# A change to a kernel

A Trainium2 kernel in raw Bass. Each change is traced through the code before it is run; then its result is given, and at the end why.

## The inputs

From the reference program:

~~~python
D_MODEL = 1024
BATCH = 1
SEQ = 512
DEPTH = 1
GRID_W = 64
CTX_LEN = 256
SSD_EXPAND = 2
D_INNER = SSD_EXPAND * D_MODEL
SSD_HEADDIM = 64
SSD_HEADS = D_INNER // SSD_HEADDIM
SSD_GROUPS = 4
SSD_STATE = 128
SSD_CONV = 5
SSD_CHUNK = 128
D_BC = SSD_GROUPS * SSD_STATE
D_XBC = D_INNER + 2 * D_BC
POOL_WINDOWS = (2, 4, 8, 16)
POOL_WIDTH = D_MODEL
POOL_GROUPS = len(POOL_WINDOWS)
POOL_GROUP_DIM = POOL_WIDTH // POOL_GROUPS
IN_SPLITS = (D_INNER, D_INNER + D_XBC, D_INNER + D_XBC + 2 * SSD_HEADS,
             D_INNER + D_XBC + 2 * SSD_HEADS + POOL_WIDTH)
IN_COLS = IN_SPLITS[-1] + 2 * D_MODEL
MOE_GROUPS = 4
MOE_EXPERTS_PER_GROUP = 8
MOE_EXPERTS = MOE_GROUPS * MOE_EXPERTS_PER_GROUP
MOE_TOP_K = 2
D_EXPERT = 512
MOE_BLOCK = 256
DEEPNORM_ALPHA = (2.0 * DEPTH) ** 0.25
DEEPNORM_BETA = (8.0 * DEPTH) ** -0.25
NORM_EPS = 1e-5
HEAD_DIM = 64
ATTN_HEADS = 8
ATTN_WIDTH = ATTN_HEADS * HEAD_DIM
ROPE_DIM = HEAD_DIM // 4
ROPE_THETA = 500000.0
HG_HEADS = 4
def setup_inputs(seed=0):
    out = dict(first_inputs(seed))
    for name, value in second_inputs(seed + 1).items():
        if name != "x":
            out[name + "_2"] = value
    return out
def setup_inputs(seed=0):
    import zlib
    import numpy as np
    out = dict(_drawn_inputs(seed))
    spreads = {}
    factors = {'ctx': 3.192,
     'conv_b': 4.468,
     'd_skip': 3.529,
     'b_router_group': 4.961,
     'b_router_expert': 6.749,
     'ffn1_norm_2': 5.463,
     'mix_norm_2': 3.493,
     'q_norm_2': 8.0,
     'k_norm_2': 8.0,
     'hg_out_norm_2': 7.486,
     'ffn2_norm_2': 7.761}
    for name, (base, spread) in spreads.items():
        noise = np.random.default_rng([zlib.crc32(name.encode()), seed]).standard_normal(out[name].shape)
        drawn = base * np.exp(spread * noise) if base else spread * noise
        out[name] = __import__('jax').numpy.asarray(drawn.astype(out[name].dtype))
    for name, factor in factors.items():
        out[name] = (out[name] * factor).astype(out[name].dtype)
    return out
~~~

## The kernel

This version passes the check below. Parts that the changes do not touch are left out, as marked.

~~~python
from contextlib import ExitStack
import numpy as np
import concourse.bass as bass
from concourse import mybir
F32 = mybir.dt.float32
FR = mybir.dt.float32r
I32 = mybir.dt.int32
U32 = mybir.dt.uint32
ALU = mybir.AluOpType
ACT = mybir.ActivationFunctionType
AX = mybir.AxisListType
ALPHA = 2.0 ** 0.25
# ... lines 13 to 22 left out
_n = 0
for _name, _w in (("b_ada", 48), ("b_gate", 16), ("conv_w", 120), ("conv_b", 24), ("ssd_g", 16),
                  ("pool_scale", 8), ("ln1_g", 8), ("ln1_b", 8), ("ln2_g", 8), ("ln2_b", 8),
                  ("n1", 8), ("nm", 8), ("n2", 8), ("qn", 1), ("kn", 1), ("lb0", 4), ("lb1", 4),
                  ("hn", 1), ("cc", 16)):
    PC[_name] = _n
    _n += _w
NPC = _n
PR_DTB, PR_ALOG, PR_SKIP, PR_RB = 0, 64, 128, 160
NPR = 196
KM = {}
_n = 0
for _name in ("ident", "ones", "o1024", "o2048", "hb", "o128", "triU", "triL", "sU", "sL", "mF", "mB", "psw",
              "iota"):
    KM[_name] = _n
    _n += 128
KM["iotag"] = _n
_n += 32
KM["tok"] = _n
_n += 8
KM["aid"] = _n
_n += 8
KM["slot"] = _n
# ... lines 46 to 51 stand in the diff
NKM = _n
class Signal:
    def __init__(self, sem, counted, step=1):
        self.sem, self.counted, self.step = sem, counted, step
        self.n, self.at = 0, {}
    def next(self, key=None):
        self.n += self.step
        if key is not None:
            self.at[key] = self.n
        return self.sem, self.step
    def mark(self, key):
        self.at[key] = self.n
    def when(self, key):
        return self.sem, self.counted.get(key, 1)
# ... lines 66 to 70 left out
    def wait_ge(self, sem, value):
        if value > self.passed.get(sem.name, 0):
            self.e.wait_ge(sem, value)
            self.passed[sem.name] = value
# ... lines 75 to 78 left out
        self.of = {}
# ... lines 80 to 83 left out
        self.of[key] = i
        return self.banks[i]
    def give(self, key, signal, done):
        self.free.append((self.of[key], signal, done))
    def __getitem__(self, key):
        return self.banks[self.counted.get(key, 0)]
def resolve(I, key):
# ... lines 91 to 99 stand in the diff
        return w[:, 4 * key[2]:4 * key[2] + 4, c * 256:(c + 1) * 256]
    if name == "pm":
        return w[c][:, 2 * key[2]:2 * key[2] + 2, :]
    if name in ("pw", "wdt", "wr"):
        return w[:, c:c + 4, :] if name == "pw" else w[:, :, :]
    k0 = key[2] if len(key) > 2 else 0
    k1 = min(k0 + 1024, w.shape[2])
# ... lines 107 to 112 left out
        self.slot, self.before, self.half, self.half_before = [], [], [], []
# ... lines 114 to 116 left out
        self.split, self.at, self.limit = 0, 0, len(self.keys)
        for e, (what, key, _kind) in enumerate(events):
# ... lines 119 to 159 left out
        self.pe_out, self.dve_out, self.act_out = pe_out, dve_out, act_out
# ... lines 161 to 163 left out
        self.n, self.key, self.hi, self.lo = n, key, hi, lo
class Weights:
    def __init__(self, nc, I, source, slots, halves, events, loads, w_hi, w_lo, pe_out):
        self.nc, self.I, self.source, self.slots, self.halves = nc, I, source, slots, halves
# ... lines 168 to 170 left out
    def raw(self, slot, shape):
        w = shape[1] * shape[2]
        return self.slots[slot][:, 0:w].rearrange("p (a b) -> p a b", a=shape[1])
    def take(self, pe, *key, kind="split"):
# ... lines 175 to 177 left out
        slot, half = (self.plan.slot[n], self.plan.half[n]) if self.plan.keys else (0, 0)
        shape = resolve(self.I, key).shape
        w = shape[1] * shape[2]
        if kind == "raw":
            pe.wait_ge(*self.loads[slot].when(n))
            return Tile(n, key, self.raw(slot, shape), None)
        pe.wait_ge(*self.w_lo.when(n))
        return Tile(n, key, *(self.halves[:, half, j, 0:w].rearrange("p (a b) -> p a b", a=shape[1]) for j in range(2)))
# ... lines 186 to 199 left out
    def load(self, sp, end):
        plan = self.plan
        while self.loaded < min(end, len(plan.keys)):
# ... lines 203 to 209 left out
            self.nc.sync.dma_start(self.raw(slot, source.shape), source).then_inc(*self.loads[slot].next(n))
# ... lines 211 to 215 left out
    def views(self, n):
        shape = resolve(self.I, self.plan.keys[n][0]).shape
        w = shape[1] * shape[2]
# ... lines 219 to 226 left out
    def hi(self, act, *key, taken=False):
        while self.hi_made < self.end(key, taken):
# ... lines 229 to 236 left out
            self.nc.scalar.activation(hi, raw, ACT.Copy).then_inc(*self.w_hi.next(n))
# ... lines 238 to 246 left out
def build(nc, I, outT, counted):
# ... lines 248 to 251 left out
    with ctx:
# ... lines 253 to 257 left out
        psum = Banks([ctx.enter_context(nc.psum_tensor(f"bank{i}", [128, 512], F32)) for i in range(8)],
                     counted.get("banks", {}))
        pe, dve, act, pool, sp = (Engine(e) for e in (nc.tensor, nc.vector, nc.scalar, nc.gpsimd, nc.sync))
        pe_out, dve_out, act_out, pool_out = (signal(n) for n in ("pe_out", "dve_out", "act_out", "pool_out"))
# ... lines 262 to 275 left out
        at = [0]
        def place(name, shape, dt=F32, off=None):
            w = 1
            for x in shape[1:]:
                w *= x
            o_ = at[0] if off is None else off
# ... lines 282 to 284 left out
            assert o_ + w <= WORDS, (name, o_ + w)
            return nc.alloc_sbuf_tensor_at(name, shape, dt, offset=base + 4 * o_)
        cur = [0]
        def here(name, shape, dt=F32):
            w = 1
            for x in shape[1:]:
                w *= x
            t_ = place(name, shape, dt, off=cur[0])
            cur[0] += (w + 7) // 8 * 8
            return t_
# ... lines 295 to 304 left out
        km = place("km", [128, NKM])
# ... lines 306 to 310 left out
        sm = place("sm", [128, 80])
# ... lines 312 to 318 left out
        TMP = [place(f"tmp{i}", [128, 512]) for i in range(6)]
# ... lines 320 to 349 left out
        CBT = here("CBT", [128, 512])
        XC = here("XC", [128, 2, 512])
        Bc = here("Bc", [128, 2, 128])
        ST = [here(f"ST{d}", [128, 512]) for d in range(2)]
# ... lines 354 to 359 stand in the diff
        TQ = [TMP[4], TMP[5]]
        ZB = [SQ2, RA]
        phase(W1)
        ACC = here("ACC", [128, 8, 512])
# ... lines 364 to 389 left out
        more = here("more", [128, NMORE, 1024])
# ... lines 391 to 421 left out
        def rc(*shape):
            w = 1
            for x in shape:
# ... lines 425 to 428 left out
            if len(shape) == 2:
                return v.rearrange("p (a b) -> p a b", a=shape[0])
            if len(shape) == 3:
                return v.rearrange("p (a b c) -> p a b c", a=shape[0], b=shape[1])
# ... lines 433 to 436 left out
        X, Y_, Q, R1, BL = rc(4, 2), rc(4, 2), rc(4, 2), rc(4, 2), rc(4, 2)
        PRD = rc(4, 2, 32)
        LE = rc(NOV, 32)
        SBA = rc(8, 128)
# ... lines 441 to 447 stand in the diff
        lw = sm[:, 16:40]
        dc = sm[:, 40:48]
        mm, transpose = nc.tensor.matmul, nc.tensor.transpose
        activation = nc.scalar.activation
        tensor_tensor, tensor_scalar = nc.vector.tensor_tensor, nc.vector.tensor_scalar
        scalar_tensor_tensor = nc.vector.scalar_tensor_tensor
        def K(name, w=128, p=128):
            return km[0:p, KM[name]:KM[name] + w]
        def C(name, i, w=1):
            return pc[:, PC[name] + i:PC[name] + i + w]
        def bc(ap, n):
            return ap.unsqueeze(2).to_broadcast([ap.shape[0], ap.shape[1], n])
# ... lines 460 to 463 left out
        def cols(i, n=1):
            return slice(i * 128, (i + n) * 128)
        ring = Weights(nc, I, lambda k: resolve(I, k),
                       [raw[:, i, :] for i in range(NRAW)] + [early[:, i, :] for i in range(NMORE)]
                       + [more[:, i, :] for i in range(NMORE)], HLB, counted.get("tiles", []),
                       w_load + w_early + w_more, w_hi, w_lo, pe_out)
        def prod(bank, parts, start=True, stop=True, ready=None):
# ... lines 471 to 478 left out
        def feature(bank, w, xh, xl, k0=0, n=8, **kw):
            return prod(bank, [(w.hi[:, k, :], w.lo[:, k, :], xh[:, k0 + k, :], xl[:, k0 + k, :]) for k in range(n)],
                        **kw)
        def pe_modulation(blocks):
            turns = psum.take(pe, ("turned", blocks[0]))
            mrow = TMP[0] if blocks[0] == 0 else FB[0]
            def turned(b):
                pe.wait_ge(*act_out.when(("mrow", b)))
# ... lines 487 to 502 stand in the diff
                        yield
                if b > blocks[0]:
                    turned(b - 1)
                psum.give(("mrow", b), act_out, ("mrow", b))
# ... lines 507 to 509 left out
        def pe_fill():
# ... lines 511 to 519 left out
            for c in range(4):
                ws = [ring.take(pe, "wu", c, a) for a in range(2)]
                for i in range(4):
                    bank = psum.take(pe, ("wu", c, i))
                    prod(bank[:, 0:256], [(HTh[:, k, cols(i)], HTl[:, k, cols(i)], ws[k // 4].hi[:, k % 4, :],
# ... lines 525 to 532 left out
        def pe_turn(key, srcs, signal, ready=None):
# ... lines 534 to 536 left out
            for j, src in enumerate(srcs):
                ins = transpose(bank[:, cols(j)], src, K("ident"))
            ins.then_inc(*pe_out.next(key))
            psum.give(key, signal, key)
        def pe_gate(g):
            for j in range(4):
# ... lines 543 to 545 left out
                for c in range(4):
                    ins = transpose(bank[:, cols(c)], Y[:, c, cols(j)], K("ident"))
# ... lines 548 to 563 left out
        def pe_scan(gap):
# ... lines 565 to 577 left out
            for i in range(6):
                ins = transpose(bank[:, i * 64:(i + 1) * 64], CA[0][0:64, cols(i)], K("ident", 64, 64))
# ... lines 580 to 587 left out
            for i in range(4):
                mm(v1[:, i, 0:32], K("triU"), aa[:, i, 0:32], start=True, stop=True)
                mm(v1[:, i, 32:64], K("triL"), aa[:, i, 32:64], start=True, stop=True)
                mm(v2[:, i, :], K("ones"), aa[:, i, :], start=True, stop=True)
            v3 = b2[:, 256:384].rearrange("p (t h) -> p t h", t=2)
            mm(v3[:, 0, 0:32], K("sL"), aa[:, 4, 0:32], start=True, stop=False)
            mm(v3[:, 0, 0:32], K("ones"), aa[:, 5, 0:32], start=False, stop=True)
            mm(v3[:, 1, 0:32], K("sL"), aa[:, 5, 0:32], start=True, stop=True)
            mm(v3[:, 0, 32:64], K("sU"), aa[:, 4, 32:64], start=True, stop=True)
            mm(v3[:, 1, 32:64], K("sU"), aa[:, 5, 32:64], start=True, stop=False)
            mm(v3[:, 1, 32:64], K("ones"), aa[:, 4, 32:64], start=False, stop=True).then_inc(*pe_out.next("acs"))
# ... lines 599 to 603 left out
            for i in range(4):
                ins = transpose(bank[0:64, cols(i)], acs[:, i, :], K("ident"))
            ins.then_inc(*pe_out.next("ats"))
            psum.give("ats", dve_out, "ats")
            def place_chunk(kind, xc):
                ca = CA[PLACE[xc]]
                done = act_out.when(("conv", xc))
                if kind != "c":
                    pe_turn(("turn", xc), [ca[:, cols(c)] for c in range(4)], act_out, done)
                    pe_turn(("turnc", xc), [ca[:, 514 + c * 128:642 + c * 128] for c in range(2)], dve_out)
            gating = iter(())
            for g in range(4):
# ... lines 616 to 637 left out
                for c in range(4):
                    ins = mm(bank[:, cols(c)], BT[:, cols(c)], CTt[:, cols(c)], start=True, stop=True)
# ... lines 640 to 653 left out
                for step in range(4):
                    cs_ = (step, 3 - step)
                    for d in range(2):
# ... lines 657 to 661 left out
                        mm(bank[:, :], CTt[:, cols(cs_[d])], ST[d][:, :], start=True, stop=True).then_inc(
# ... lines 663 to 677 left out
                for h in range(8):
# ... lines 679 to 686 left out
                    for c in range(4):
                        for d in range(2):
                            ins = mm(bank[:, c * 64:(c + 1) * 64], E4[h % 2][d][:, cols(c)], XD[h % 2][:, d, c, :],
# ... lines 690 to 695 left out
        def pe_statistics(i):
            bank = psum.take(pe, ("square", i))
            def sums():
                for j in range(4):
                    pe.wait_ge(*dve_out.when(("square", i, j)))
                    mm(bank[:, :], K("o1024"), TMP[2 + j % 2][:, :], start=(j == 0), stop=(j == 3)).then_inc(
# ... lines 702 to 704 left out
        def pe_norm(i):
            bank = psum.take(pe, ("mean", i))
            pe.wait_ge(*dve_out.when(("mean", i)))
            mm(bank[:, :], K("o1024"), SQ[:, :], start=True, stop=True).then_inc(*pe_out.next(("mean", i)))
# ... lines 709 to 713 left out
        def pe_branches(gating):
            pe_out.mark("scan")
            for n in range(2):
# ... lines 717 to 725 left out
                if n == 0:
# ... lines 727 to 730 left out
                    mm(bank[:, :], K("o2048"), SQ[:, :], start=True, stop=True).then_inc(*pe_out.next("yzsum"))
# ... lines 732 to 864 left out
        def pe_combine():
            for k in range(8):
                bank = psum.take(pe, ("yl", k))
                pe.wait_ge(*dve_out.when(("yl", 3)))
                for i in range(4):
                    ins = transpose(bank[:, cols(i)], YL[:, i, cols(k)], K("ident"))
# ... lines 871 to 910 left out
        def pe_qk():
            for n in range(10):
# ... lines 913 to 918 left out
                if 0 <= n - 1 < 8:
# ... lines 920 to 922 left out
                    mm(bank[:, :], K("hb"), TMP[m % 2][:, :], start=True, stop=True).then_inc(*pe_out.next(("qksum", m)))
                    psum.give(("qksum", m), act_out, ("ln", "qk", m))
                    psum.give(("qk", m), dve_out, ("qkn", m))
                if 0 <= n - 2 < 8:
# ... lines 927 to 929 left out
                    mm(bank[:, :], K("psw"), TMP[2 + m % 2][:, :], start=True, stop=True).then_inc(
# ... lines 931 to 933 left out
        def pe_vi():
            for nm in ("w2v", "w2i"):
                for c in range(2):
                    ws = [ring.take(pe, nm, c, a) for a in range(2)]
                    for i in range(4):
                        bank = psum.take(pe, (nm, c, i))
                        prod(bank[:, 0:256], [(HTh[:, k, cols(i)], HTl[:, k, cols(i)], ws[k // 4].hi[:, k % 4, :],
# ... lines 941 to 948 left out
        def pe_recurrence():
            for h in range(4):
# ... lines 951 to 971 left out
                for c in range(4):
                    ins = mm(bank[:, cols(c)], KD[:, cols(c)], QD[:, cols(c)], start=True, stop=True)
                ins.then_inc(*pe_out.next(("att", h)))
                psum.give(("att", h), dve_out, ("att", h))
                pe_turn(("kwt", h), [KW[:, cols(c)] for c in range(4)], act_out, dve_out.when(("kw", h)))
# ... lines 977 to 979 left out
                for c in range(8):
                    pp = slice(64 * (c % 2), 64 * (c % 2) + 64)
                    mm(b4[c % 2][:, cols(c // 2)], KWT[pp, c // 2, :], HV[pp, c // 2, cols(h)], start=True,
# ... lines 983 to 988 left out
                for c in range(4):
                    for j in range(2):
                        cj = 2 * c + j
                        cs = slice(cj * 64, (cj + 1) * 64)
                        pe.wait_ge(*dve_out.when(("carried", h, cj)))
                        mm(bank[:, cs], HV[:, c, cols(h)], ATT[:, cs], start=True, stop=False)
# ... lines 995 to 999 left out
                mm(bank[:, :], K("o128"), REC, start=True, stop=True).then_inc(*pe_out.next(("recsum", h)))
# ... lines 1001 to 1003 left out
        def pe_mix(squares):
# ... lines 1005 to 1008 left out
            turns = [pe_qk(), pe_vi()]
            for i in range(10):
                next(turns[0])
                if i in (2, 5):
                    next(turns[1])
                    next(turns[1])
            for _v in turns[1]:
                pass
            rec = pe_recurrence()
            for n in range(34):
                if n < 32:
                    h, qt = n // 4, n % 4
                    ps = slice(64 * (h % 2), 64 * (h % 2) + 64)
# ... lines 1022 to 1024 left out
                    mm(bank[:, 0:nk], QT[ps, h // 2, cols(qt)], KT[ps, h // 2, 0:nk], start=True, stop=True).then_inc(
                        *pe_out.next(("s", n)))
                    psum.give(("s", n), dve_out, ("s", n))
                if 0 <= n - 1 < 32:
# ... lines 1029 to 1032 left out
                    for k in range(m % 4 + 1):
                        ins = transpose(bank[:, cols(k)], PB[m % 3][:, cols(k)], K("ident"))
                    ins.then_inc(*pe_out.next(("pt", m)))
                    psum.give(("pt", m), act_out, ("pt", m))
                if 0 <= n - 2:
                    m = n - 2
                    h, qt = m // 4, m % 4
                    ps = slice(64 * (h % 2), 64 * (h % 2) + 64)
# ... lines 1041 to 1044 left out
                    for k in range(qt + 1):
                        ins = mm(bo[ps, cols(qt)], VV[:, k, h * 64:(h + 1) * 64], PT[m % 2][:, k, :],
# ... lines 1047 to 1064 left out
        def act_modulation(blocks):
            mrow = TMP[0] if blocks[0] == 0 else FB[0]
            for b in blocks:
# ... lines 1068 to 1070 left out
                if blocks[0]:
                    ring.hi(act, "wada", b, 3)
                act.wait_ge(*pe_out.when(("mrow", b, 3)))
                if b > blocks[0]:
# ... lines 1075 to 1081 stand in the diff
                act.wait_ge(*pe_out.when(key))
                act.wait_ge(*spilled[i].now())
                activation(FB[i][:, 0:w], psum[key][:, 0:w], ACT.Copy).then_inc(*act_out.next(key))
                act.wait_ge(*act_out.now())
# ... lines 1086 to 1101 left out
        def act_gate(g):
            for j in range(4):
# ... lines 1104 to 1110 left out
                activation(ZB[j % 2][:, :], ZB[j % 2][:, :], ACT.Silu).then_inc(*act_out.next(("zs", q)))
                act.wait_ge(*pool_out.when(("sq", q)))
                activation(YZT[j % 2][:, :], YZT[j % 2][:, :], ACT.Copy, scale=C("ssd_g", q)).then_inc(
# ... lines 1114 to 1117 left out
            for d in range(2):
                act.wait_ge(*dve_out.when(("seg", g, h, d)))
                activation(E4[h % 2][d][:, :], E4[h % 2][d][:, :], ACT.Exp).then_inc(*act_out.next(("dec", g, h, d)))
        def act_start():
# ... lines 1122 to 1128 stand in the diff
            for _m in act_modulation(range(4)):
                pass
            for k in range(8):
                act.wait_ge(*dve_out.when(("xm", k)))
                activation(HTh[:, k, :], XT[:, k, :], ACT.Copy).then_inc(*act_out.next(("ht", k)))
            ring.hi(act, "back", 0)
            for k in range(8):
                act.wait_ge(*dve_out.when(("cm", k)))
                activation(HCh[:, k, :], CTX[:, k, :], ACT.Copy).then_inc(*act_out.next(("hc", k)))
            act.wait_ge(*dve_out.when("pad"))
        def act_scan(gap):
# ... lines 1140 to 1142 left out
            activation(CA[0][0:64, 0:512], psum["dt"][0:64, :], ACT.Copy).then_inc(*act_out.next("dt"))
            act.wait_ge(*pe_out.when("dtc"))
            activation(CA[0][0:64, 512:768], psum["dtc"][0:64, 0:256], ACT.Copy).then_inc(*act_out.next("dtc"))
# ... lines 1146 to 1153 left out
            activation(sm[:, 0:64], pr[:, PR_ALOG:PR_ALOG + 64], ACT.Exp).then_inc(*act_out.next("alog"))
# ... lines 1155 to 1164 left out
            activation(ats[:, 0, :], psum["ats"][0:64, :], ACT.Copy).then_inc(*act_out.next("ats"))
            activation(oneh[:, :, 0], K("ident", 64, 64), ACT.Copy).then_inc(*act_out.next("oneh"))
            def place_chunk(g, kind, xc):
# ... lines 1168 to 1175 left out
                dst = XS[:, :, cols(q)] if kind == "x" else Bt[:, :, :]
                activation(dst, psum[("turn", xc)][:, :].rearrange("p (t n) -> p t n", t=4), ACT.Copy).then_inc(
# ... lines 1178 to 1180 left out
            for g in range(4):
                made = None
                for kind, xc in ORDER[g]:
# ... lines 1184 to 1188 left out
                    activation(CB[i][:, 2:514], psum[("conv", xc)][:, :], ACT.Copy).then_inc(*act_out.next(("in", xc)))
                    n = 512
                    if kind != "c":
                        n = 770
                        act.wait_ge(*pe_out.when(("convc", xc)))
                        activation(CB[i][:, 516:772], psum[("convc", xc)][:, 0:256], ACT.Copy).then_inc(
                            *act_out.next(("inc", xc)))
                    act.wait_ge(*dve_out.when(("tap", xc)))
                    activation(CA[i][:, 0:n], CA[i][:, 0:n], ACT.Silu).then_inc(*act_out.next(("conv", xc)))
# ... lines 1198 to 1205 left out
                activation(CBT[:, :], psum[("cb", g)][:, :], ACT.Copy).then_inc(*act_out.next(("cb", g)))
# ... lines 1207 to 1209 left out
                for d in range(2):
                    act.wait_ge(*pe_out.when(("state", g, d)))
                    activation(ST[d][:, :], psum[("state", g, d)][:, :], ACT.Copy).then_inc(
# ... lines 1213 to 1223 left out
        def act_rsqrt(key, out, bank, eps):
            activation(out, bank, ACT.Ln, bias=K(eps, 1)).then_inc(*act_out.next(("ln", *key)))
# ... lines 1226 to 1235 left out
        def act_branches(gating):
# ... lines 1237 to 1241 left out
            def u_hi(g):
                for m in range(2):
# ... lines 1244 to 1247 left out
                    activation(UU[g % 2][0][:, 2 * m:2 * m + 2, :], TMP[i][:, :].rearrange("p (a b) -> p a b", a=2),
                               ACT.Copy).then_inc(*act_out.next(("u", g, m)))
            for n in range(2):
                if n:
                    act.wait_ge(*pe_out.when("yzsum"))
                for k in range(8):
# ... lines 1254 to 1257 left out
                    activation(YH[:, k, :], TMP[i][:, :], ACT.Copy).then_inc(*act_out.next(("yh", n, k)))
                for c in range(8):
                    ring.hi(act, "wa", c, 1024 * n)
                    if n == 0:
                        act.wait_ge(*pe_out.when(("wa", 0, c)))
                        activation(ACC[:, c, :], psum[("wa", 0, c)][:, :], ACT.Copy).then_inc(
# ... lines 1264 to 1274 left out
            for s_ in range(5):
                if s_ < 4:
                    g = s_
                    ring.hi(act, "pm", g, 1, taken=True)
                    for j in range(2):
# ... lines 1280 to 1282 left out
                        activation(DD[g % 2][0][:, j, :], psum[("pm", g, j)][:, :], ACT.Copy).then_inc(
# ... lines 1284 to 1287 left out
                if s_:
# ... lines 1289 to 1291 left out
                    for m in range(2):
# ... lines 1293 to 1296 left out
                        activation(TMP[4 + m][:, :], psum[("pw", g, m)][:, :], ACT.Copy,
                                   scale=C("pool_scale", k)).then_inc(*act_out.next(("pw", g, m)))
                        act.wait_ge(*act_out.now())
                        activation(YPh[:, k, :], TMP[4 + m][:, :], ACT.Copy).then_inc(*act_out.next(("yp", k)))
                    if g % 2:
                        ring.hi(act, "pw", 2 * g - 2)
            for c in range(8):
                for half, name in enumerate(("ga", "gp")):
                    i = FETCH[(name, c)]
                    act.wait_ge(*fetched[i].when((name, c)))
                    activation(TMP[i][:, :], TMP[i][:, :], ACT.Sigmoid, bias=C("b_gate", 8 * half + c)).then_inc(
# ... lines 1308 to 1311 left out
            for k in range(8):
                activation(MGh[:, k, :], ACC[:, k, :], ACT.Copy).then_inc(*act_out.next(("mg", k)))
# ... lines 1314 to 1319 left out
            for k in range(8):
                act.wait_ge(*dve_out.when(("h2f", k)))
                activation(HTh[:, k, :], HF[:, k, :], ACT.Copy).then_inc(*act_out.next(("h2", k)))
            for k in range(8):
                activation(XT[:, k, :], XT[:, k, :], ACT.Identity, scale=C("ln1_g", k), bias=C("ln1_b", k)).then_inc(
                    *act_out.next(("ln1", k)))
        def act_router():
            ring.hi(act, "wr", 0)
            act.wait_ge(*pe_out.when("lg"))
            activation(LGT[:, :], psum["lg"][0:36, :], ACT.Copy).then_inc(*act_out.next("lg"))
            for i in range(4):
                for q in range(2):
                    act.wait_ge(*pe_out.when(("hr", i, q)))
                    activation(HR[:, i, cols(4 * q, 4)].rearrange("p (t n) -> p t n", t=4),
                               psum[("hr", i, q)][:, :].rearrange("p (t n) -> p t n", t=4), ACT.Copy).then_inc(
                        *act_out.next(("hr", i, q)))
                act.wait_ge(*act_out.now())
                nc.scalar.dma_start(H2[cols(i), :], HR[:, i, :]).then_inc(*h2_out.next(i))
# ... lines 1338 to 1342 left out
        def act_experts(ring, psum, S, blocks):
            def turn_in(j):
                i = j % 2
                for q in range(2):
                    act.wait_ge(*S.pe_out.when(("xg", j, q)))
                    if j > 1:
                        act.wait_ge(*S.pe_out.when(("eu", j - 2, 3)))
                    activation(XGh[i][:, 4 * q:4 * q + 4, :],
                               psum[("xg", j, q)][:, :].rearrange("p (k n) -> p k n", k=4), ACT.Copy).then_inc(
                        *S.act_out.next(("xg", j, q)))
            def last(j):
# ... lines 1354 to 1359 left out
                for n in range(2):
                    activation(YO[i][:, cols(4 * n, 4)], psum[("yo", j, n)][:, :], ACT.Copy).then_inc(
                        *S.act_out.next(("yo", j, n)))
            turn_in(0)
            for j, (b, e) in enumerate(blocks):
                i = j % 2
                for name in ("eg", "eu"):
                    for a in range(4):
                        ring.hi(act, name, e, a)
                act.wait_ge(*S.pe_out.when(("eg", j, 3)))
                if j > 1:
                    act.wait_ge(*S.pe_out.when(("gt", j - 2)))
                activation(GT[i][:, :], psum[("eg", j)][:, :], ACT.Silu).then_inc(*S.act_out.next(("silu", j)))
# ... lines 1373 to 1379 left out
                activation(GTh[i][:, :, :], psum[("gt", j)][:, :].rearrange("p (k n) -> p k n", k=4),
                           ACT.Copy).then_inc(*S.act_out.next(("gt", j)))
            last(len(blocks) - 1)
        def act_combine():
# ... lines 1384 to 1387 left out
            for i in range(4):
                act.wait_ge(*y_in[i].when("y"))
                activation(YL[:, i, :], YI[:, i, 0, :], ACT.Copy, scale=wk[:, i, 0:1]).then_inc(
# ... lines 1391 to 1395 left out
            for k in range(8):
                act.wait_ge(*dve_out.when(("n2m", k)))
                activation(XT[:, k, :], XT[:, k, :], ACT.Identity, scale=C("ln2_g", k), bias=C("ln2_b", k)).then_inc(
# ... lines 1399 to 1401 left out
        def act_rms(name):
            act.wait_ge(*pe_out.when(("square", name, 3)))
            act_rsqrt((name,), RA[:, :], psum[("square", name)][:, :], "eps6")
            for k in range(8):
                act.wait_ge(*dve_out.when((name, "x", k)))
                activation(HTh[:, k, :], TMP[4 + k % 2][:, :], ACT.Copy).then_inc(*act_out.next((name, k)))
        def act_ffn(name, w1, w3, w2, after):
            act_rms(name)
            act.wait_ge(*pe_out.when(("squares", name)))
            for half in range(2):
                for f in range(11):
# ... lines 1413 to 1419 left out
                    activation(TMP[f % 2][:, :], psum[(w1, half, f)][:, :], ACT.Silu).then_inc(
# ... lines 1421 to 1424 left out
                    activation(FAh[:, f, :], TMP[f % 2][:, :], ACT.Copy).then_inc(*act_out.next(("fa", name, half, f)))
# ... lines 1426 to 1444 left out
        def act_vi():
            for nm, dst in (("w2v", VV), ("w2i", HV)):
                for c in range(2):
                    ring.hi(act, nm, c, 1, taken=True)
                    for i in range(4):
# ... lines 1450 to 1452 left out
                        activation(dst[:, i, c * 256:(c + 1) * 256], psum[(nm, c, i)][:, 0:256], ACT.Copy).then_inc(
# ... lines 1454 to 1456 left out
        def act_recurrence():
            for h in range(4):
# ... lines 1459 to 1479 left out
                activation(HGB, psum[("g", h)][:, :], ACT.Silu).then_inc(*act_out.next(("hg", h)))
                yield
                act.wait_ge(*pe_out.when(("kwt", h)))
                activation(KWT, psum[("kwt", h)][:, :].rearrange("p (t n) -> p t n", t=4), ACT.Copy).then_inc(
# ... lines 1484 to 1492 left out
        def act_mix():
            act_rms("nm")
            act.wait_ge(*pe_out.when("mix"))
            turns = [act_qk(), act_vi()]
            for i in range(10):
                next(turns[0])
                if i in (2, 5):
                    next(turns[1])
                    next(turns[1])
            for _v in turns[1]:
# ... lines 1503 to 1508 left out
            for n in range(34):
# ... lines 1510 to 1514 left out
                if 0 <= n - 1 < 32:
# ... lines 1516 to 1521 left out
                    activation(PT[m % 2][:, 0:k, :], psum[("pt", m)][:, 0:k * 128].rearrange("p (k n) -> p k n", k=k),
                               ACT.Copy).then_inc(*act_out.next(("pt", m)))
# ... lines 1524 to 1526 left out
            for c in range(8):
                act.wait_ge(*dve_out.when(("o", 7) if c < 4 else ("mxr", 3)))
                activation(MXh[:, c, :], MX[:, c, :], ACT.Copy).then_inc(*act_out.next(("mx", c)))
# ... lines 1530 to 1561 left out
        def dve_gate(g):
            for j in range(4):
                q = 4 * g + j
                yield
                dve.wait_ge(*act_out.when(("zs", q)))
                dve.wait_ge(*pe_out.when(("gate", q)))
                if q > 1:
                    dve.wait_ge(*yz_out[j % 2].when(q - 2))
# ... lines 1570 to 1575 stand in the diff
            dve.wait_ge(*dve_out.now())
            tensor_scalar(mod[:, 8:16, :], mod[:, 8:16, :], 1.0, None, ALU.add).then_inc(*dve_out.next("mod01"))
            dve.wait_ge(*dve_out.now())
            dve.wait_ge(*x_in.when("ctx"))
# ... lines 1580 to 1593 left out
        def dve_decayed(g, h):
            for d in range(2):
# ... lines 1596 to 1603 left out
                for c in range(4):
                    ins = scalar_tensor_tensor(out=E4[h % 2][d][:, cols(c)], in0=psum[("sums", g, h, d)][:, cols(c)],
                                               scalar=acs[:, c, hh:hh + 1], in1=K("mF" if d == 0 else "mB"),
                                               op0=ALU.subtract, op1=ALU.min)
                ins.then_inc(*dve_out.next(("seg", g, h, d)))
        def dve_scan(gap):
# ... lines 1610 to 1642 left out
            tensor_tensor(aa, dec[:, :, :], sm[:, 0:64].unsqueeze(1).to_broadcast([128, 6, 64]), ALU.mult).then_inc(
# ... lines 1644 to 1660 left out
            def place_chunk(g, kind, xc):
# ... lines 1662 to 1666 left out
                dst = XC[:, :, cols(xc - 4 * g)] if kind == "x" else Bc[:, :, :]
# ... lines 1668 to 1678 left out
            for g in range(4):
                made = None
                for kind, xc in ORDER[g]:
# ... lines 1682 to 1695 left out
                    tensor_scalar(CA[i][:, 0:n], CB[i][:, 0:n], C("conv_w", xc * 5), C("conv_b", xc), ALU.mult,
                                  ALU.add).then_inc(*dve_out.next())
                    for j in range(1, 5):
                        own()
                        scalar_tensor_tensor(out=CA[i][:, 0:n], in0=CB[i][:, j:j + n], scalar=C("conv_w", xc * 5 + j),
# ... lines 1701 to 1791 left out
        def dve_branches(gating):
# ... lines 1793 to 1867 left out
            tensor_tensor(hg_, C("ln1_g", 0, 8), mod[:, 32:40, 0], ALU.mult).then_inc(*dve_out.next())
            tensor_tensor(hb_, C("ln1_b", 0, 8), mod[:, 32:40, 0], ALU.mult).then_inc(*dve_out.next())
# ... lines 1870 to 1881 left out
        def dve_router():
# ... lines 1883 to 1981 left out
            tensor_tensor(SBB[:, :, 1, :], SBB[:, :, 0, :], bc(K("aid", 8), NBLK), ALU.mult).then_inc(*dve_out.next())
            own()
            tensor_tensor(SBB[:, :, 0, :], SBB[:, :, 0, :], bc(K("tok", 8), NBLK), ALU.mult).then_inc(
# ... lines 1985 to 1987 left out
            tensor_scalar(em, v, 0.0, K("slot", 1), ALU.is_equal, ALU.mult).then_inc(*dve_out.next())
# ... lines 1989 to 2022 left out
        def dve_experts(ring, psum, S, blocks):
# ... lines 2024 to 2034 left out
            for j, (b, e) in enumerate(blocks):
# ... lines 2036 to 2039 left out
                dve.wait_ge(*S.act_out.when(("silu", j)))
                dve.wait_ge(*S.pe_out.when(("eu", j, 3)))
                tensor_tensor(GT[i][:, :], GT[i][:, :], psum[("eu", j)][:, :], ALU.mult).then_inc(
# ... lines 2043 to 2180 left out
        def dve_mix():
# ... lines 2182 to 2185 left out
            turns = [dve_qk(), dve_vi()]
# ... lines 2187 to 2193 left out
            tensor_tensor(lw[:, 0:4], C("lb0", 0, 4), C("lb1", 0, 4), ALU.max).then_inc(*dve_out.next())
            own()
            tensor_tensor(lw[:, 4:8], C("lb0", 0, 4), lw[:, 0:4], ALU.subtract).then_inc(*dve_out.next())
            tensor_tensor(lw[:, 8:12], C("lb1", 0, 4), lw[:, 0:4], ALU.subtract).then_inc(*dve_out.next("lw"))
# ... lines 2198 to 2311 left out
        def pool_branches(gating):
            def fetch(key, src):
# ... lines 2314 to 2326 left out
                if len(src.shape) == 3:
# ... lines 2328 to 2356 left out
            nc.gpsimd.dma_start(XT[:, :, :], I["xT"]).then_inc(*x_again.next("x"))
# ... lines 2358 to 2365 left out
        def pool_experts(S, blocks):
            def gather(j):
# ... lines 2368 to 2370 left out
                nc.gpsimd.indirect_dma_start(
                    XG[i][:, :], None, H2, bass.IndirectOffsetOnAxis(ap=ix[:, 0, b:b + 1], axis=0),
                    bounds_check=511, oob_is_err=False).then_inc(*S.gathered[i].next(j))
            def scatter(j):
# ... lines 2375 to 2378 left out
                nc.gpsimd.indirect_dma_start(
                    YD, bass.IndirectOffsetOnAxis(ap=ix[:, 1, b:b + 1], axis=0), YO[i][:, :], None,
# ... lines 2381 to 2397 left out
        def pool_mix():
# ... lines 2399 to 2401 left out
            nc.gpsimd.dma_start(CS[:, :, :], I["cs"]).then_inc(*tables_in.next("cs"))
            nc.gpsimd.dma_start(AL[:, :], I["al"]).then_inc(*tables_in.next("al"))
            nc.gpsimd.dma_start(RST[:, :], I["rst"]).then_inc(*tables_in.next("rst"))
# ... lines 2405 to 2419 left out
        nc.sync.dma_start(pc[:, :], I["pc"]).then_inc(*params_in.next("pc"))
# ... lines 2421 to 2463 left out
        with nc.If(nov > 0):
            o_pe, o_dve, o_act, o_hi, o_lo = (signal("o_" + n) for n in ("pe", "dve", "act", "hi", "lo"))
# ... lines 2466 to 2469 left out
                    e.wait_ge(*s.when("experts"))
                e.wait_ge(*scattered.when(31))
            found = {}
            def theirs(key):
# ... lines 2474 to 2481 stand in the diff
            ring2 = Weights(nc, I, theirs, [raw[:, i, :] for i in range(NRAW)], HLB, counted.get("o_tiles", []), o_load,
                            o_hi, o_lo, o_pe)
            psum2 = Banks([psum.banks[i] for i, _s, _d in psum.free], counted.get("o_banks", {}))
            blocks = [(32 + j, j) for j in range(NOV)]
# ... lines 2486 to 2521 left out
        table.update(tiles=ring.events, o_tiles=ring2.events, banks=psum.of, o_banks=psum2.of)
        assert first or table == counted, [n for n in table if table[n] != counted[n]]
        return table
def program(nc, arrays, counted):
    aps = {n: nc.dram_tensor("in_" + n, a.shape, F32, kind="ExternalInput").ap() for n, a in arrays.items()}
    out = nc.dram_tensor("out_x", (128, 8, 512), F32, kind="ExternalOutput").ap()
    return build(nc, aps, out, counted)
def _chunks(w):
    k, n = w.shape
    return np.ascontiguousarray(w.reshape(k // 128, 128, n // 128, 128).transpose(2, 1, 0, 3)).reshape(
        n // 128, 128, k)
# ... lines 2533 to 2538 stand in the diff
    f = np.float32
    i = np.arange(128)
    m, n = i[:, None], i[None, :]
    km = np.zeros((128, NKM), f)
    def put(name, a):
        a = np.asarray(a, f)
        km[:, KM[name]:KM[name] + a.shape[1]] = a
    put("ident", m == n)
    put("ones", np.ones((128, 128)))
    put("o1024", np.full((128, 128), 1 / 1024))
    put("o2048", np.full((128, 128), 1 / 2048))
    put("hb", (m // 64 == n // 64) / 64)
    put("o128", np.full((128, 128), 1 / 128))
    put("triU", m <= n)
    put("triL", m >= n)
    put("sU", m < n)
    put("sL", m > n)
    put("mF", np.where(n >= m, 0, -1e30))
    put("mB", np.where(n <= m, 0, -1e30))
    md = n % 64
    put("psw", ((md < 8) & (m == n + 8)) | ((md >= 8) & (md < 16) & (m == n - 8)))
    put("iota", np.broadcast_to(n, (128, 128)))
    put("iotag", np.broadcast_to(np.arange(32)[None] // 8, (128, 32)))
    t, k = np.arange(8)[None] // 2, np.arange(8)[None] % 2
# ... lines 2563 to 2568 stand in the diff
    pos = np.arange(512)
    inv = (f(500000.0) ** (-np.arange(0, 16, 2, dtype=f) / f(16))).astype(f)
    ang = pos.astype(f)[:, None] * inv[None]
    cs = np.zeros((128, 2, 512), f)
# ... lines 2573 to 2581 left out
    al = np.where(cnt > 0, np.log(np.maximum(cnt, 1)), -1e30).astype(f).reshape(4, 128, 512).transpose(1, 0, 2)
    rst = np.broadcast_to((pos % 64 != 0).astype(f)[None], (128, 512))
    pm = np.zeros((4, 512, 512), f)
    for g, w in enumerate((2, 4, 8, 16)):
        def win(n_):
            a = np.arange(n_)
# ... lines 2588 to 2590 left out
    pm = pm.reshape(4, 4, 128, 512).transpose(0, 2, 1, 3)
    c = np.ascontiguousarray
    al = np.concatenate([al[:, i, 0:128 * (i + 1)] for i in range(4)], axis=1)
    return {"km": km, "cs": cs, "al": c(al), "rst": c(rst), "pm": c(pm)}
def _lay_out(x):
# ... lines 2596 to 2598 left out
    pc = [_cols(a["b_ada"][0]), _cols(a["b_gate"][0]),
          a["conv_w"][0].reshape(5, 24, 128).transpose(2, 1, 0).reshape(128, 120), _cols(a["conv_b"][0]),
# ... lines 2601 to 2604 left out
          np.stack([_cols(a["c"][0]), _cols(a["c_ctx"])], axis=2).reshape(128, 16)]
    pr = np.concatenate([a["dt_bias"].reshape(-1), a["a_log"].reshape(-1), a["d_skip"].reshape(-1),
                         a["b_router_group"].reshape(-1), a["b_router_expert"].reshape(-1)])
    wre = a["w_router_expert"][0].transpose(1, 0, 2).reshape(1024, 32)
    ab = w2
    r = {
        "pc": np.ascontiguousarray(np.concatenate(pc, axis=1)),
        "pr": np.ascontiguousarray(np.broadcast_to(pr[None], (128, NPR))),
        "xT": _rows(np.ascontiguousarray(a["x"][0].T)), "ctxT": _rows(np.ascontiguousarray(a["ctx"][0].T)),
        "wada": _rows(a["w_ada"][0]), "wdt": _rows(w_in[:, 5120:5184]),
        "wz": _chunks(w_in[:, 0:2048]), "wxbc": _chunks(w_in[:, 2048:5120]),
        "wu": _rows(w_in[:, 5184:6208]), "wg": _chunks(w_in[:, 6208:8256]),
# ... lines 2617 to 2623 stand in the diff
        "f21": _chunks(a["ffn2_w1_2"][0]), "f23": _chunks(a["ffn2_w3_2"][0]), "f22": _chunks(a["ffn2_w2_2"][0]),
    }
    r.update(_constants())
    return r
def kernel(**inputs):
# ... lines 2629 to 2636 left out
    return np.ascontiguousarray(y.transpose(2, 1, 0).reshape(1, 512, 1024))
~~~

## The check

Each version is built for the chip and then run in the instruction-level simulator with its race detector on. The run must end, and the outputs must be finite and agree with the reference within bounds. A version can fail by a data race, a semaphore race, a deadlock, NaN or inf, wrong values, a read of memory that it has not written, or a refusal by the build. The simulator fills memory that was never written with NaN and refuses most reads of bytes that still belong to an earlier tile.

## Change 1, to the kernel above

~~~diff
--- before.py
+++ after.py
@@ -46,6 +46,8 @@
 _n += 1
 KM["hgm"] = _n
 _n += 128
+KM["sel"] = _n
+_n += 8
 KM["eps5"] = _n
 KM["eps6"] = _n + 1
 _n += 8
@@ -91,9 +93,9 @@
     name, c = key[0], key[1]
     w = I[name]
     if name in ("eg", "eu"):
-        return w[c].rearrange("(k p) n -> p k n", p=128)[:, 2 * key[2]:2 * key[2] + 2, :]
+        return w[c][:, 2 * key[2]:2 * key[2] + 2, :]
     if name == "ed":
-        return w[c].rearrange("(k p) n -> p k n", p=128)[:, key[2]:key[2] + 1, :]
+        return w[c][:, key[2]:key[2] + 1, :]
     if name == "wada":
         return w[:, 2 * key[2]:2 * key[2] + 2, c * 512:(c + 1) * 512]
     if name in ("wu", "w2v", "w2i"):
@@ -354,6 +356,7 @@
         XCW = here("XCW", [128, 2, 512])
         XD = [here(f"XD{i}", [128, 2, 4, 64]) for i in range(2)]
         FB = [here(f"FB{i}", [128, 512]) for i in range(2)]
+        SC = here("SC", [128, 8, 32])
         assert cur[0] <= W0 + 4096 + 8192
         E4 = [[TMP[0], TMP[1]], [TMP[2], TMP[3]]]
         SE = [TMP[2], TMP[3]]
@@ -441,7 +444,6 @@
         SBB = rc(8, 2, NBLK)
         fl = rc(2, NBLK)
         em = rc(2, NBLK)
-        sc = sm[:, 64:80]
         aa = TMP[5][:, 0:384].rearrange("p (t h) -> p t h", t=6)
         dtr, ab, e_, u_, l_ = (TMP[i][:, 0:384] for i in range(5))
         hg_, hb_ = sm[:, 0:8], sm[:, 8:16]
@@ -487,16 +489,19 @@
                 pe.wait_ge(*consts_in.when("pr"))
                 for c in range(4):
                     o_ = 2 * (4 * b + c)
-                    ins = mm(turns[:, o_:o_ + 2], mrow[0:2, cols(c)], K("ident", 2, 2), start=True, stop=True)
+                    ins = mm(turns[:, o_:o_ + 2], mrow[:, cols(c % 2)], K("sel", 4)[:, c // 2 * 2:c // 2 * 2 + 2],
+                             start=True, stop=True)
                 ins.then_inc(*pe_out.next(("turned", b)))
             for b in blocks:
                 bank = psum.take(pe, ("mrow", b))
                 pe.wait_ge(*act_out.when("silu"))
                 for a in range(4):
                     w = ring.take(pe, "wada", b, a, kind="raw")
-                    for k in range(2):
-                        ins = mm(bank[0:2, :], sc[:, 4 * a + 2 * k:4 * a + 2 * k + 2], w.hi[:, k, :],
-                                 start=(a + k == 0), stop=(a + k == 4))
+                    for half in range(2):
+                        for k in range(2):
+                            j = 2 * half + k
+                            ins = mm(bank[32 * j:32 * j + 32, 0:256], SC[:, 2 * a + k, :],
+                                     w.hi[:, k, 256 * half:256 * half + 256], start=(a == 0), stop=(a == 3))
                     ins.then_inc(*pe_out.next(("mrow", b, a)))
                     ring.done(w)
                     if a == 1:
@@ -1075,7 +1080,7 @@
                     act.wait_ge(*pe_out.when(("turned", b - 1)))
                 elif blocks[0]:
                     act.wait_ge(*spilled[0].now())
-                activation(mrow[0:2, :], psum[("mrow", b)][0:2, :], ACT.Copy).then_inc(*act_out.next(("mrow", b)))
+                activation(mrow[:, 0:256], psum[("mrow", b)][:, 0:256], ACT.Copy).then_inc(*act_out.next(("mrow", b)))
                 yield
         def act_fill():
             def spill(i, key, dst, w):
@@ -1122,7 +1127,8 @@
             nc.scalar.dma_start(km[:, :], I["km"]).then_inc(*consts_in.next("km"))
             nc.scalar.dma_start(pr[:, :], I["pr"]).then_inc(*consts_in.next("pr"))
             act.wait_ge(*params_in.when("pc"))
-            activation(sc, C("cc", 0, 16), ACT.Silu).then_inc(*act_out.next("silu"))
+            act.wait_ge(*dve_out.when("sc0"))
+            activation(SC[:, :, 0:2], C("cc", 0, 16).rearrange("p (k s) -> p k s", s=2), ACT.Silu).then_inc(*act_out.next("silu"))
             act.wait_ge(*act_out.now())
             nc.scalar.dma_start(XT[:, :, :], I["xT"]).then_inc(*x_in.next("x"))
             nc.scalar.dma_start(CTX[:, :, :], I["ctxT"]).then_inc(*x_in.next("ctx"))
@@ -1570,6 +1576,7 @@
                 tensor_tensor(YZT[j % 2][:, :], ZB[j % 2][:, :], psum[("gate", q)][:, :], ALU.mult).then_inc(
                     *dve_out.next(("yz", q)))
         def dve_start():
+            nc.vector.memset(SC[:, :, :], 0.0).then_inc(*dve_out.next("sc0"))
             dve.wait_ge(*params_in.when("pc"))
             for _m in dve_modulation(range(4)):
                 pass
@@ -2474,8 +2481,7 @@
                 j = key[1]
                 if j not in found:
                     found[j] = nc.sync.value_load(eidi[0:1, j:j + 1], min_val=0, max_val=31)
-                v = I[key[0]].rearrange("e (k p) n -> e p k n", p=128)[bass.ds(found[j], 1)]
-                v = v.rearrange("e p k n -> p (e k) n")
+                v = I[key[0]][bass.ds(found[j], 1)].rearrange("e p k n -> p (e k) n")
                 if key[0] == "ed":
                     return v[:, key[2]:key[2] + 1, :]
                 return v[:, 2 * key[2]:2 * key[2] + 2, :]
@@ -2533,6 +2539,9 @@
 def _rows(w):
     k, n = w.shape
     return np.ascontiguousarray(w.reshape(k // 128, 128, n).transpose(1, 0, 2))
+def _parts(w):
+    e, k, n = w.shape
+    return np.ascontiguousarray(w.reshape(e, k // 128, 128, n).transpose(0, 2, 1, 3))
 def _cols(v):
     return v.reshape(-1, 128).T
 def _constants():
@@ -2563,6 +2572,8 @@
     put("tok", t * 128 + m + 1)
     put("aid", (t * 128 + m) * 2 + k + 1)
     put("slot", 1025.0 + m)
+    s4 = np.arange(4)[None]
+    put("sel", (m % 32 == s4 % 2) & (m // 64 == s4 // 2))
     put("eps5", np.full((128, 1), 1e-5))
     put("eps6", np.full((128, 1), 1e-6))
     km[:, KM["hgm"]:KM["hgm"] + 128] = np.where((m // 64 == n // 64) & (m <= n), 1, 0).astype(np.uint32).view(f)
@@ -2617,7 +2628,7 @@
         "pw": _rows(a["pool_w"][0].reshape(1024, 256)),
         "wa": _chunks(a["w_branch_a"][0]), "wb": _chunks(a["w_branch_b"][0]), "wo": _chunks(a["w_out"][0]),
         "wr": _rows(np.concatenate([a["w_router_group"][0], wre], axis=1)),
-        "eg": a["w_expert_gate"][0], "eu": a["w_expert_up"][0], "ed": a["w_expert_down"][0],
+        "eg": _parts(a["w_expert_gate"][0]), "eu": _parts(a["w_expert_up"][0]), "ed": _parts(a["w_expert_down"][0]),
         "w2in": _chunks(np.concatenate([ab[:, 0:1024], ab[:, 1536:2560], ab[:, 3072:3584]], axis=1)),
         "w2v": _rows(ab[:, 1024:1536]), "w2i": _rows(ab[:, 2560:3072]), "wo2": _chunks(a["w_out_2"][0]),
         "f11": _chunks(a["ffn1_w1_2"][0]), "f13": _chunks(a["ffn1_w3_2"][0]), "f12": _chunks(a["ffn1_w2_2"][0]),
~~~

### Trace

1. The hunks, in order.
- `KM["sel"]`: eight new columns of `km`; `hgm` keeps its offset, `eps5`/`eps6` move by 8.
- `resolve`: `eg`, `eu`, `ed` lose the rearrange and index `w[c]` directly.
- `SC = here("SC", [128, 8, 32])`: 256 words per partition, placed after `FB`, before the space assert.
- `sc = sm[:, 64:80]` is removed.
- `turned`: the stationary operand becomes `mrow[:, cols(c % 2)]` over 128 partitions, the moving operand two `sel` columns.
- `mrow` matmuls: four groups per bank, on partitions `32*j:32*j+32`, columns 0:256, with `start=(a == 0)`, `stop=(a == 3)`.
- `act_modulation` copies `[:, 0:256]` of all partitions into `mrow`.
- `act_start` waits on `dve_out` key `"sc0"`, then writes `SC[:, :, 0:2]`.
- `dve_start` gains a memset of `SC` that increments `dve_out`.
- `theirs` loses one rearrange.
- `_parts`, the `sel` constant and the host layout of the expert weights.

2. Expert layout. `_parts` turns `[e, k, n]` into `[e, 128, k/128, n]`, element `[e, p, kk, n] = w[e, kk*128 + p, n]`. That equals the old view `"(k p) n -> p k n"`. For `eg`, `key[2]` of 0 to 3 selects `kk` 0:2 up to 6:8 of 8; for `ed`, 512/128 gives 4 rows. In `theirs` the array already has shape `e p k n`, which the remaining rearrange expects. The shapes agree on both paths.

3. Is the PSUM accumulation sound? At `a == 0` the order is j = 0, 1, 2, 3, each with `start=True`, on partitions 0:32, 32:64, 64:96, 96:128. The Trainium skill, "PSUM — Partial Sum Buffer", states that a first matmul clears the written-bits of the whole bank only on the quadrants it writes, and that groups in different quadrants of one bank are independent. Each j owns one quadrant. At `a` = 1, 2, 3 each group accumulates, and `a == 3` carries `stop`. Group j = 2·half + k sums `SC[:, 2a+k, :]` against `w.hi[:, k, 256*half:...]`, so k = 0 covers chunks 0, 2, 4, 6 and k = 1 covers 1, 3, 5, 7. No group clears another's bits.

4. Operand legality. The stationary operand is `[128, 32]`, the moving operand `[128, 256]`, the output 32 partitions × 256 fp32, half a bank. The Trainium skill, "TensorE: Matmul & The Clock Gate", allows output tile positions at 0/32/64/96 and reports a measured 4×4 packing. It also notes a quadrant-3 bug in its XBUS table, but states no refusal of an output at partition 96 from it. All four matmuls use the same row tile (partition 0), so the row-tile collision rule does not apply. `SC`, `mrow` and `km` are all F32, as `sc` was. The increment sits on the last matmul, and that page states matmuls finish in program order.

5. Does `turned` give the old value? `sel[m, s] = (m % 32 == s % 2) & (m // 64 == s // 2)`. Column 0 is one at m = 0, 32; column 1 at 1, 33; column 2 at 64, 96; column 3 at 65, 97. For c = 0: `mrow[:, 0:128]`, `sel` 0:2, sums partitions 0 and 32 (half 0, k = 0 and 1), weight columns 0:128. For c = 1: columns 128:256 of half 0. For c = 2: `cols(0)`, `sel` 2:4, partitions 64 and 96, weight columns 256:384. For c = 3: 384:512. `SC[p, kk, s]` comes from `cc` laid out as `(k s)`, matching the old `sc[:, 4a+2k : +2]`, which is chunk 2a+k. The sums match the old 8-chunk contraction.

6. Unwritten memory. `turned` now reads all 128 partitions of `mrow[:, 0:256]`; the ACT copy writes exactly that. The PSUM source has all 128 partitions × 256 columns written by the four groups. Rows 2:32 of each quadrant come from `SC[:, :, 2:32]`, zeroed by the memset, so they are 0 times finite weights. `K("sel", 4)` is filled by `put`; the four spare columns are zeros. `turned` still has `pe.wait_ge(*consts_in.when("pr"))` before reading `km`; which DMA that value covers is as before.

7. Ordering on `SC`. The memset increments `dve_out` under `"sc0"`; ACT has `act.wait_ge(*dve_out.when("sc0"))` before its Silu; PE has `pe.wait_ge(*act_out.when("silu"))` before the matmuls. The chain memset, Silu, matmul is ordered by completion increments. The memset is first in `dve_start` with no wait ahead, so no cycle forms: ACT waits for value 1 from an instruction that needs nothing. Other `dve_out` keys shift by one, and `when` reads them from the counted table, which `table == counted` checks. The next DVE instructions touch modulation data, not `SC`.

8. Does `SC` live long enough? This is the new exposure: `sc` sat in `sm`, placed by `place`, while `SC` sits in a phase region allotted by `here`. `pe_modulation` has a second call with `blocks[0]` nonzero, using `mrow = FB[0]`. `FB` is allotted in the same phase directly before `SC`, so that call runs while this phase's buffers are live, and `SC` overlaps none of them. The memset runs at kernel start, so an earlier phase aliasing these bytes would overwrite them before the second call. The early buffers `XT`, `CTX`, `HTh`, `HCh` and `early` are placed in lines left out, and the start of this phase is left out as well. The printed lines show no writer of these bytes between the Silu and the last `mrow` matmul. `ACC` at `phase(W1)` is written in `act_branches`, after the scan.

9. Space. The assert `cur[0] <= W0 + 4096 + 8192` now includes 256 more words. Printed buffers: CBT 512, XC 1024, Bc 256, ST 1024, XCW 1024, XD 1024, FB 1024, SC 256, 6144 words in all; the earlier ones of the phase are left out, so the total cannot be formed. `km` grows by 8 words, 32 bytes.

10. Removed code. No wait leaves with the removed lines. The waits in `act_modulation` guarding `mrow` stay: `("mrow", b, 3)` before the PSUM read, `("turned", b - 1)` before overwriting, and `spilled[0].now()` for `FB[0]`. They guard the whole buffer by instruction completion, so the wider partition range is covered. `turned` waits on `act_out.when(("mrow", b))` before reading.

11. Weighing. The layout, selection matrix, quadrant groups and semaphore chain all close on printed lines. The riskiest new accesses are the read of `SC` in the second `pe_modulation` call, ordered by `pe.wait_ge(*act_out.when("silu"))` and placed beside `FB`, whose aliasing by early buffers is not printed, and the matmul output at partition 96, which the tile-position rule allows. The space assert is a smaller open point. No printed line leads to a failure, so the version is expected to pass.

Verdict before the run: it passes the check (chance of passing: 66 in 100).

### Result

The version passed the check. It also gave the right result on a Trainium2 chip.

## Why change 1 passed

A near version failed with a data race:

~~~text
PsumBankConflict: PSUM bank conflict (core 0): PE WRITE(bank0) and the earlier PE WRITE(bank0) both use PSUM bank 0, partitions 0-31, and nothing orders them: the earlier instruction is PE instruction #34 and engine PE is only synchronized with PE instructions through #16. PSUM collision: two Tensor Engine matmuls from different row tiles (stationary operands at SBUF partitions 0 and 64, tiling mode 64x128) write the same PSUM bank quadrant (partitions 0-127 and 0-127) without ordering. The PE array runs different row tiles of one tiling mode concurrently; on trn2 this is NRT error 1004 (PSUM_COLLISION) at 4 or more fp32 columns per matmul and silently wrong sums at 1-2 columns.
[cut]
~~~

From that version to this one:

~~~diff
--- before.py
+++ after.py
@@ -489,7 +489,7 @@
                 pe.wait_ge(*consts_in.when("pr"))
                 for c in range(4):
-                    o_, p = 2 * (4 * b + c), slice(64 * (c // 2), 64 * (c // 2) + 64)
-                    ins = mm(turns[:, o_:o_ + 2], mrow[p, cols(c % 2)], km[p, KM["sel"]:KM["sel"] + 2], start=True,
-                             stop=True)
+                    o_ = 2 * (4 * b + c)
+                    ins = mm(turns[:, o_:o_ + 2], mrow[:, cols(c % 2)], K("sel", 4)[:, c // 2 * 2:c // 2 * 2 + 2],
+                             start=True, stop=True)
                 ins.then_inc(*pe_out.next(("turned", b)))
             for b in blocks:
@@ -2573,5 +2573,6 @@
     put("aid", (t * 128 + m) * 2 + k + 1)
     put("slot", 1025.0 + m)
-    put("sel", m % 32 == np.arange(2)[None])
+    s4 = np.arange(4)[None]
+    put("sel", (m % 32 == s4 % 2) & (m // 64 == s4 // 2))
     put("eps5", np.full((128, 1), 1e-5))
     put("eps6", np.full((128, 1), 1e-6))
~~~

The weakest place is `turned`, where four matmuls with no wait between them write two columns each of one bank, `turns`, over partitions 0 to 127. The near version cut the stationary operand by halves: `mrow[p, cols(c % 2)]` with `p = slice(64 * (c // 2), 64 * (c // 2) + 64)`. For c = 0, 1 it starts at partition 0, for c = 2, 3 at partition 64: the message's "stationary operands at SBUF partitions 0 and 64, tiling mode 64x128", both writing bank 0. `turns` is the first bank that `pe_modulation` takes; counted from its first matmul, with 16 `mrow` matmuls per block, #16 ends block 0, #32 ends block 1 and #34 is c = 1 of the first `turned`, which c = 2 follows from partition 64.

The rule comes from the message and from the Trainium skill, "PSUM — Partial Sum Buffer": different row tiles of one tiling mode run at once and must not write the same bank and quadrant unordered; disjoint columns do not help.

This version reads `mrow[:, cols(c % 2)]` on all 128 partitions, so every matmul has the same row tile. The half is chosen by data: `(m // 64 == s4 // 2)` puts zeros in `sel` on the other 64 partitions. The earlier passing kernel was safe likewise, since `mrow[0:2, cols(c)]` always started at partition 0. The four `mrow` groups also share one row tile and write separate quadrants.

The trace in hindsight. Steps 3 to 7 decided it: separate quadrants for the four groups, the `sel` sums, the zeroed `SC`, the chain memset, Silu, matmul. The row-tile rule was applied in step 4 to the `mrow` matmuls alone; step 5 ran `turned` for values and steps 1 and 6 noted its 128 partitions, without asking whether its writes into `turns` collide, which is where the near version broke. Steps 8 and 9 rested on left-out lines. The build accepted the space assert and the output at partition 96; the simulator met no overwrite of `SC`; the correct chip run supports the fourth quadrant for this shape.

To carry over. When a change makes several unsynchronized matmuls write one PSUM bank, list the start partition and tiling mode of each stationary operand as well as the output quadrants: different row tiles of one tiling mode into the same bank and quadrant collide even on disjoint columns. Check this for small selector matmuls too, not just the main accumulation.
